# A change to a kernel

A Trainium2 kernel in Tile for eight cores. Each change is traced through the code before it is run; then its result is given, and at the end why.

## The inputs

From the reference program:

~~~python
D_MODEL = 1024
BATCH = 1
SEQ = 1024
DEPTH = 1
N_HEADS_ATTN = 8
HEAD_DIM = 64
D_ATTN = N_HEADS_ATTN * HEAD_DIM
Q_BLOCK = 128
D_SSM = D_MODEL // 2
SSM_GROUP = 16
N_SSM_GROUPS = D_SSM // SSM_GROUP
SSM_STATE = 64
DT_MIN = 1e-3
DT_MAX = 1e-1
N_EXPERT_GROUPS = 4
EXPERTS_PER_GROUP = 8
N_EXPERTS = N_EXPERT_GROUPS * EXPERTS_PER_GROUP
TOP_K = 2
D_EXPERT = D_MODEL // 4
D_IN_PROJ = 3 * D_ATTN + N_HEADS_ATTN + D_SSM + 2 * D_MODEL
EPS = 1e-6
NEG_INF = -1e30
kernel_name = "hybrid_fox_s5_hier_moe_block"
~~~

## The kernel

This version passes the check below. Parts that the changes do not touch are left out, as marked.

~~~python
import concourse.bass as bass
import concourse.tile as tile
from concourse import mybir
BF = mybir.dt.bfloat16
F16 = mybir.dt.float16
F32 = mybir.dt.float32
I32 = mybir.dt.int32
OP = mybir.AluOpType
AF = mybir.ActivationFunctionType
AX = mybir.AxisListType
CORES = ("core_a", "core_b", "hbm")
GROUPS = [list(range(8))]
EPS = 1e-6
CAP = 24
HC = CAP // 2
NS = 4 * CAP
NSL = 8 * NS
MAGIC = 12582912.0
TWO_PI = 6.283185307179586
def input_shard_spec():
    return {
        "ssm_A_re": (None, CORES, None),
        "ssm_A_im": (None, CORES, None),
        "ssm_log_dt": (None, CORES),
        "ssm_B_re": (None, CORES, None, None),
        "ssm_B_im": (None, CORES, None, None),
        "ssm_C_re": (None, CORES, None, None),
        "ssm_C_im": (None, CORES, None, None),
        "ssm_D": (None, CORES),
        "b_forget": (None, CORES),
    }
def bc(ap, axis, n):
    u = ap.unsqueeze(axis)
    shape = list(u.shape)
    shape[axis] = n
    return u.to_broadcast(shape)
def kernel(tc, ins, outs):
    nc = tc.nc
    V, A, G, PE, SY = nc.vector, nc.scalar, nc.gpsimd, nc.tensor, nc.sync
# ... lines 40 to 43 left out
    with es:
        ET = mybir.EngineType
        es.enter_context(tc.manual_schedule(engines={ET.PE, ET.Activation, ET.DVE, ET.SP, ET.Pool}))
        P = es.enter_context(tc.tile_pool(name="persist", bufs=1))
        DR = es.enter_context(tc.tile_pool(name="dram", bufs=1, space=bass.MemoryType.DRAM))
        ps_t = es.enter_context(tc.tile_pool(name="ps_t", bufs=2, space=bass.MemoryType.PSUM))
        ps_m = es.enter_context(tc.tile_pool(name="ps_m", bufs=2, space=bass.MemoryType.PSUM))
        ps_a = es.enter_context(tc.tile_pool(name="ps_a", bufs=2, space=bass.MemoryType.PSUM))
        def sb(pool, shape, dt, name, tag=None):
            return pool.tile(shape, dt, name=name, tag=tag) if tag else pool.tile(shape, dt, name=name)
        def pt(shape, dt=F32, name="pt"):
            return ps_t.tile(shape, dt, tag="t", name=name)
        def pm(shape=(128, 512), name="pm"):
            return ps_m.tile(list(shape), F32, tag="m", name=name)
        def pa(shape=(128, 2, 512), name="pa"):
            return ps_a.tile(list(shape), F32, tag="a", name=name)
        def rsq_ops(o, x, shape, name):
            t = sb(pA, shape, F32, name + "t")
            y = sb(pA, shape, F32, name + "y")
            ops = [
                lambda: V.tensor_scalar(out=t[:].bitcast(I32), in0=x.bitcast(I32), scalar1=1, scalar2=None, op0=OP.logical_shift_right),
                lambda: V.tensor_scalar(out=y[:].bitcast(I32), in0=t[:].bitcast(I32), scalar1=-1.0, scalar2=float(0x5F3759DF), op0=OP.mult, op1=OP.add),
            ]
            for it in range(2):
                ops += [
                    lambda: V.tensor_tensor(out=t[:], in0=y[:], in1=y[:], op=OP.mult),
                    lambda: V.scalar_tensor_tensor(out=t[:], in0=t[:], scalar=0.5, in1=x, op0=OP.mult, op1=OP.mult),
                    lambda it=it: V.scalar_tensor_tensor(out=o if it else y[:], in0=t[:], scalar=1.5, in1=y[:], op0=OP.subtract, op1=OP.mult),
                ]
            return ops
        def weave(*chains):
            chains = [list(c) for c in chains]
            while any(chains):
                for c in chains:
                    if c:
                        c.pop(0)()
        def rsq(o, x, shape, name):
            weave(rsq_ops(o, x, shape, name))
        w_in = ins["w_in"].rearrange("o (k p) n -> p (o k) n", p=128)
        pA_cm = tc.tile_pool(name="phA", bufs=1)
        pA = pA_cm.__enter__()
# ... lines 85 to 89 left out
            def __init__(self, dsts):
                self.cm = tc.collective(replica_groups=GROUPS, shared_outs=[d[:] for d in dsts], sems=len(dsts))
                self.c = self.cm.__enter__()
                self.n = 0
            def send(self, dst, src, **kw):
                sem = self.c.sems[self.n]
                self.n += 1
                inc = self.c.remote_dma_broadcast_einops(dst[:], src[:], remote_sem=sem, **kw)
                self.c.wait_inc(sem, inc, acquire=[dst[:]])
            def close(self):
                self.cm.__exit__(None, None, None)
# ... lines 101 to 110 left out
        are = sb(pA, [128, 4], BF, "are")
# ... lines 112 to 121 left out
        A.dma_start(out=gm[:], in_=ins["norm_mix_g"].rearrange("o (k p) -> p (o k)", p=128))
        A.dma_start(out=ldt[:], in_=ins["ssm_log_dt"][0].partition_broadcast(128))
# ... lines 124 to 171 left out
        G.affine_select(out=idf[:], in_=idf[:], compare_op=OP.not_equal, fill=1.0, base=0, pattern=[[-1, 128]], channel_multiplier=1)
        idb = sb(P, [128, 128], BF, "idb")
        idh = sb(P, [128, 128], F16, "idh")
        G.tensor_copy(out=idb[:], in_=idf[:])
# ... lines 176 to 180 left out
        G.dma_start(out=Cs[:, 0:64], in_=ins["ssm_C_re"].rearrange("o g c n -> (o g c) n"))
        G.dma_start(out=Cs[:, 64:128], in_=ins["ssm_C_im"].rearrange("o g c n -> (o g c) n"))
# ... lines 183 to 185 left out
        G.dma_start(out=dbc[:].rearrange("p g c -> p (g c)"), in_=ins["ssm_D"][0].partition_broadcast(128))
        qA = sb(pA, [67, 1024], F16, "qA")
        kA = sb(pA, [67, 1024], F16, "kA")
        qB = sb(pA, [128, 1024], F16, "qB")
        kB = sb(pA, [128, 1024], F16, "kB")
        Tq = sb(pA, [128, 8, 128], F16, "Tq")
        Tk = sb(pA, [128, 8, 128], F16, "Tk")
        Tc = sb(pA, [128, 8, 67], F16, "Tc")
        one8 = sb(pA, [128, 8], F32, "one8")
        Vt = sb(pA, [128, 8, 64], F16, "Vt")
# ... lines 196 to 200 left out
        A.copy(out=gmf[:], in_=gm[:])
        A.activation(out=dt_[:], in_=ldt[:], func=AF.Exp)
# ... lines 203 to 211 left out
        fl = sb(pA, [128, 8], F32, "fl")
        zph = {}
        def xtile(j, eng):
            tp = pt([128, 8, 128], BF, "tp")
            for k in range(8):
                PE.transpose(tp[:, k, :], xs[j // 2][:, j % 2, k * 128:(k + 1) * 128], idb[:])
            if eng is V:
                V.tensor_copy(out=xTs[:, :, :, j], in_=tp[:])
            else:
                A.copy(out=xTs[:, :, :, j], in_=tp[:])
        def zslot(j):
            if j < 4:
                return 0, j
            return j // 2 - 1, j % 2
        def zhi(j):
            g, m = zslot(j)
            if m == 0:
                zph[g] = pa((128, 4, 256), "zp") if g < 2 else pm((128, 2, 256), "zp2")
            for k in range(8):
                PE.matmul(zph[g][:, m, 0:193], xTs[:, k, :, j], whi[:, k, :], start=(k == 0), stop=False)
        def zlo(j):
            g, m = zslot(j)
            for k in range(8):
                PE.matmul(zph[g][:, m, 0:129], xTs[:, k, :, j], wlo[:, k, :], start=False, stop=(k == 7))
        def zmm(j):
            zhi(j)
            zlo(j)
        GR = ((0, 4), (4, 6), (6, 8))
        def zsq(g):
            a, b = GR[g]
            A.activation(out=sq[:, a:b, :], in_=zph[g][:, 0:b - a, 0:128], func=AF.Square)
        def zuc(g):
            a, b = GR[g]
            A.copy(out=zu[:, a:b, :], in_=zph[g][:, 0:b - a, 129:193])
        def zred(g):
            a, b = GR[g]
            V.tensor_reduce(out=ssqk[:, a:b, :], in_=sq[:, a:b, :].rearrange("p j (a d) -> p j a d", a=2), axis=AX.X, op=OP.add)
# ... lines 249 to 253 left out
        G.tensor_tensor(out=whi[:, :, 129:193], in0=wur[:], in1=bc(gm[:], 2, 64), op=OP.mult)
        V.tensor_tensor(out=wfs[:], in0=wf[:, :, 0], in1=gmf[:], op=OP.mult)
        V.tensor_copy(out=whi[:, :, 128], in_=wfs[:])
# ... lines 257 to 264 left out
        A.activation(out=junk[:], in_=xown[:], func=AF.Square, accum_out=ssn[:])
        link.send(ssa, ssn, repeat="R p f -> S p R f")
        ard = sb(pA, [128, 4], F32, "ard")
        V.tensor_tensor(out=ard[:], in0=are[:], in1=dt_[:], op=OP.mult)
        trn = sb(pA, [128, 4], F32, "trn")
        V.scalar_tensor_tensor(out=trn[:], in0=aim[:], scalar=1.0 / TWO_PI, in1=dt_[:], op0=OP.mult, op1=OP.mult)
        pw = sb(pA, [128, 4, 17], F32, "pw")
        V.tensor_tensor(out=pw[:], in0=bc(ard[:], 2, 17), in1=bc(io17[:], 1, 4), op=OP.mult)
        ph = sb(pA, [128, 4, 17], F32, "ph")
        V.tensor_tensor(out=ph[:], in0=bc(trn[:], 2, 17), in1=bc(io17[:], 1, 4), op=OP.mult)
        f8 = sb(pA, [128, 4], F32, "f8")
        f8r = sb(pA, [128, 4], F32, "f8r")
        V.tensor_scalar(out=f8[:], in0=trn[:], scalar1=8.0, scalar2=None, op0=OP.mult)
        mag = sb(pA, [128, 4, 17], F32, "mag")
        A.activation(out=mag[:], in_=pw[:], func=AF.Exp)
        def trig_args(src, n, name):
            r = sb(pA, [128, 4, n], F32, name + "r", name + "rs")
            q = sb(pA, [128, 4, n], F32, name + "q")
            a = sb(pA, [128, 4, n], F32, name + "a")
            return (r, q, a), [
                lambda: V.tensor_scalar(out=q[:], in0=src, scalar1=MAGIC, scalar2=-MAGIC, op0=OP.add, op1=OP.add),
                lambda: V.tensor_tensor(out=r[:], in0=src, in1=q[:], op=OP.subtract),
                lambda: V.scalar_tensor_tensor(out=a[:], in0=r[:], scalar=-1.0, in1=r[:], op0=OP.mult, op1=OP.min),
            ]
        def trig_act(r, q, a):
            A.activation(out=q[:], in_=r[:], func=AF.Sin, scale=TWO_PI * 0.9999999)
            A.activation(out=a[:], in_=a[:], func=AF.Sin, scale=TWO_PI, bias=hpi[:])
            return q, a
# ... lines 293 to 299 left out
        ph2 = sb(pA, [128, 4, 128], F32, "ph2", "ph2")
        G.tensor_tensor(out=ph2[:], in0=bc(f8[:], 2, 128), in1=bc(io128[:], 1, 4), op=OP.mult)
        sn, cs = trig_act(*tg)
        zlo(0)
        xtile(2, V)
        tw, tw_ops = trig_args(ph2[:], 128, "tw")
        zmm(1)
        xtile(3, A)
        den = sb(pA, [128, 4], F32, "den")
        t4 = sb(pA, [128, 4], F32, "t4")
        weave(tw_ops, [
            lambda: V.tensor_tensor(out=den[:], in0=are[:], in1=are[:], op=OP.mult),
            lambda: V.tensor_tensor(out=t4[:], in0=aim[:], in1=aim[:], op=OP.mult),
# ... lines 313 to 315 left out
        SIN, COS = trig_act(*tw)
        A.preload_act_table_set("natural_log_exp_and_others")
        A.mul(B2[0:64], B2[0:64], -1.0)
        Pr = sb(pA, [128, 4, 17], F32, "Pr")
        Pi = sb(pA, [128, 4, 17], F32, "Pi")
        G.tensor_tensor(out=Pr[:], in0=mag[:], in1=cs[:], op=OP.mult)
        G.tensor_tensor(out=Pi[:], in0=mag[:], in1=sn[:], op=OP.mult)
# ... lines 323 to 327 left out
        wim = sb(pA, [128, 4], F32, "wim")
        G.tensor_scalar(out=a1[:], in0=Pr[:, :, 1], scalar1=-1.0, scalar2=None, op0=OP.add)
        G.tensor_tensor(out=t5[:], in0=Pi[:, :, 1], in1=aim[:], op=OP.mult)
        G.tensor_tensor(out=t6[:], in0=Pi[:, :, 1], in1=are[:], op=OP.mult)
        G.tensor_tensor(out=t4[:], in0=a1[:], in1=are[:], op=OP.mult)
        G.tensor_tensor(out=t7[:], in0=a1[:], in1=aim[:], op=OP.mult)
        G.tensor_tensor(out=t4[:], in0=t4[:], in1=t5[:], op=OP.add)
        G.tensor_tensor(out=t6[:], in0=t6[:], in1=t7[:], op=OP.subtract)
        G.tensor_tensor(out=wre[:], in0=t4[:], in1=den[:], op=OP.mult)
        G.tensor_tensor(out=wim[:], in0=t6[:], in1=den[:], op=OP.mult)
# ... lines 338 to 342 left out
        G.tensor_tensor(out=Er[:], in0=Pr[:, :, 9:17], in1=wreb, op=OP.mult)
        G.tensor_tensor(out=e1[:], in0=Pi[:, :, 9:17], in1=wimb, op=OP.mult)
        G.tensor_tensor(out=Ei[:], in0=Pr[:, :, 9:17], in1=wimb, op=OP.mult)
        G.tensor_tensor(out=e2_[:], in0=Pi[:, :, 9:17], in1=wreb, op=OP.mult)
        G.tensor_tensor(out=Er[:], in0=Er[:], in1=e1[:], op=OP.subtract)
        G.tensor_tensor(out=Ei[:], in0=Ei[:], in1=e2_[:], op=OP.add)
        def cplx(o, r, i, x1, x2, op, n, name):
            ta = sb(pA, [128, 4, n, 16], F32, name, "cxa")
            tb = sb(pA, [128, 4, n, 16], F32, name + "b", "cxb")
            G.tensor_tensor(out=ta[:], in0=bc(r, 3, 16), in1=bc(x1, 2, n), op=OP.mult)
            G.tensor_tensor(out=tb[:], in0=bc(i, 3, 16), in1=bc(x2, 2, n), op=OP.mult)
            G.tensor_tensor(
                out=o.rearrange("p g n c -> p g (n c)"),
                in0=ta[:].rearrange("p g n c -> p g (n c)"),
                in1=tb[:].rearrange("p g n c -> p g (n c)"), op=op)
        tri = sb(P, [128, 128], F32, "tri")
        G.memset(tri[:], 1.0)
        G.affine_select(out=tri[:], in_=tri[:], compare_op=OP.is_gt, fill=0.0, base=0, pattern=[[1, 128]], channel_multiplier=-1)
        G.tensor_copy(out=idh[:], in_=idf[:])
        Bpow = sb(pA, [128, 4, 8, 16], F16, "Bpow")
        cplx(Bpow[:], Er[:], Ei[:], B1[:], B2[:], OP.add, 8, "bt")
        Bsh = sb(pA, [128, 4, 240], F16, "Bsh")
        G.memset(Bsh[:], 0.0)
        G.tensor_copy(out=Bsh[:, :, 112:128], in_=Bpow[:, :, 7, :])
        zmm(2)
        xtile(4, V)
# ... lines 369 to 372 left out
        Cn = sb(pA, [64, 2, 128], BF, "Cn")
        A.copy(out=Cn[:, 0, 0:64], in_=Cs[:, 0:64])
        A.mul(Cn[:, 0, 64:128], Cs[:, 64:128], -1.0)
        A.mul(Cn[:, 1, 0:64], Cs[:, 64:128], -1.0)
        A.mul(Cn[:, 1, 64:128], Cs[:, 0:64], -1.0)
        sel = sb(pA, [128, 8], F32, "sel")
        sel16 = sb(pA, [128, 16], F32, "sel16")
        V.tensor_reduce(out=sel[:], in_=idf[:].rearrange("p (b a) -> p b a", a=16), axis=AX.X, op=OP.add)
        V.tensor_reduce(out=sel16[:], in_=idf[:].rearrange("p (b a) -> p a b", a=16), axis=AX.X, op=OP.add)
        bff = sb(pA, [128, 1], F32, "bff")
        V.tensor_copy(out=bff[:], in_=bf_[:])
        gqk = sb(pA, [128, 64], F32, "gqk")
        V.scalar_tensor_tensor(out=gqk[:], in0=gq[:], scalar=0.125, in1=gk[:], op0=OP.mult, op1=OP.mult)
        msx = sb(pA, [128, 8], F32, "msx")
        emsx = sb(pA, [128, 8], F32, "emsx")
        rstd = sb(pA, [128, 8], F32, "rstd")
        qk = sb(pA, [128, 8, 2, 64], F32, "qk")
        rqk = sb(pA, [128, 8, 2], F32, "rqk")
        def nat(ap):
            return ap.rearrange("p (c j) -> p j c", j=8)
        def qk_stat(a, b):
            hs = slice(a, b)
            return [lambda: V.scalar_tensor_tensor(out=ssqk[:, hs], in0=ssqk[:, hs], scalar=1.0 / 64, in1=bc(emsx[:, hs], 2, 2), op0=OP.mult, op1=OP.add)] + rsq_ops(rqk[:, hs, :], ssqk[:, hs, :], [128, b - a, 2], "rq%d" % a)
        def qk_apply(a, b, gs):
            hs = slice(a, b)
            def kpart(g):
                c, d = GR[g]
                V.tensor_tensor(out=qk[:, c:d, 1], in0=zph[g][:, 0:d - c, 64:128], in1=bc(rqk[:, c:d, 1], 2, 64), op=OP.mult)
                if d == b:
                    A.copy(out=Tk[:, hs, 64:128], in_=qk[:, hs, 1])
            def qpart(g, j):
                V.scalar_tensor_tensor(out=qk[:, j, 0], in0=zph[g][:, j - GR[g][0], 0:64], scalar=rqk[:, j, 0:1], in1=gqk[:], op0=OP.mult, op1=OP.mult)
                if j == b - 1:
                    A.copy(out=Tq[:, hs, 0:64], in_=qk[:, hs, 0])
            return [lambda g=g: kpart(g) for g in gs] + [lambda g=g, j=j: qpart(g, j) for g in gs for j in range(*GR[g])] + [
                lambda: V.tensor_tensor(out=Tk[:, hs, 0:64], in0=qk[:, hs, 1], in1=Tk[:, hs, 64:128], op=OP.subtract),
                lambda: V.tensor_tensor(out=Tq[:, hs, 64:128], in0=qk[:, hs, 0], in1=Tq[:, hs, 0:64], op=OP.subtract),
            ]
        def qk_ka(h, name):
            ka = pt([64, 4, 128], F16, name)
            for j in range(4):
                PE.transpose(ka[:, j, :], Tk[:, 4 * h + j, 64:128], idh[:])
            return ka
        def qk_tqk(h, name):
            t = pm((128, 512), name)[:].bitcast(F16).rearrange("p (a j n) -> p a j n", a=2, j=4)
            for a, src in ((0, Tq), (1, Tk)):
                for j in range(4):
                    PE.transpose(t[:, a, j, :], src[:, 4 * h + j, :], idh[:])
            return t[:, 0], t[:, 1]
        V.tensor_scalar(out=msx[:], in0=ssa[:, :, 0], scalar1=1.0 / 1024, scalar2=EPS, op0=OP.mult, op1=OP.add)
        weave(rsq_ops(rstd[:], msx[:], [128, 8], "rt"), [
            lambda: V.tensor_scalar(out=emsx[:], in0=msx[:], scalar1=EPS, scalar2=None, op0=OP.mult)])
        zmm(4)
        xtile(6, V)
        zred(0)
        Rx = sb(pA, [128, 16, 8], F32, "Rx")
        V.tensor_tensor(out=Rx[:], in0=bc(sel16[:], 2, 8), in1=bc(rstd[:], 1, 16), op=OP.mult)
        xtile(7, A)
        zmm(5)
        cp = pm((128, 2, 128), "cp")
        cpb = cp[:].rearrange("p a n -> p (a n)").bitcast(BF)
        for i in range(2):
            PE.transpose(cpb[:, 64 * i:64 * i + 64], Cn[:, i, :], idb[0:64, 0:64])
        Y12 = sb(pA, [128, 2, 4, 16], F32, "Y12")
        A.copy(out=Y12[:].rearrange("p a g c -> p (a g c)"), in_=cpb[:, 0:128])
        Cpow = sb(pA, [128, 4, 9, 16], F16, "Cpow")
        cplx(Cpow[:], Pr[:, :, 0:9], Pi[:, :, 0:9], Y12[:, 0], Y12[:, 1], OP.add, 9, "ct")
        for k in range(5):
            A.mul(wvg[:, k, :], wvr[:, k, :], gmf[:, k:k + 1])
        rtok = sb(pA, [128, 8], F32, "rtok")
        rtp = pm((128, 8), "rtp")
        PE.matmul(rtp[:], Rx[:].rearrange("p a j -> p (a j)"), sel[:], start=True, stop=True)
        weave(qk_stat(0, 4), [
            lambda: V.tensor_tensor(out=fl[:, 0:4], in0=zph[0][:, :, 128], in1=rstd[:, 0:4], op=OP.mult),
        ] + [lambda k=k: V.tensor_scalar(out=wvg[:, k, :], in0=wvr[:, k, :], scalar1=gmf[:, k:k + 1], scalar2=None, op0=OP.mult) for k in range(5, 8)])
        weave(qk_apply(0, 4, [0]))
        zsq(1)
        zuc(1)
        V.tensor_copy(out=rtok[:], in_=rtp[:])
        zred(1)
        zmm(6)
        btp = pt([128, 4, 128], F16, "btp")
        for g in range(4):
            PE.transpose(btp[:, g, :], Bpow[:, g].rearrange("p j c -> p (j c)"), idh[:])
        V.tensor_tensor(out=fl[:, 4:6], in0=zph[1][:, 0:2, 128], in1=rstd[:, 4:6], op=OP.mult)
        zmm(7)
        zsq(2)
        zuc(2)
        VC = sb(pA, [128, 4, 129], F16, "VC")
        VS = sb(pA, [128, 4, 129], F16, "VS")
        uP = sb(pA, [128, 4, 8, 16], F16, "uP")
        G.tensor_tensor(
            out=uP[:].rearrange("p g j c -> p j g c"),
            in0=zu[:].rearrange("p j (g c) -> p j g c", g=4),
            in1=bc(bc(rstd[:], 2, 4), 3, 16), op=OP.mult)
        mkq = sb(P, [128, 128], BF, "mkq")
        G.memset(mkq[:], 0.0)
        G.affine_select(out=mkq[:], in_=mkq[:], compare_op=OP.is_ge, fill=-1e30, base=0, pattern=[[-1, 128]], channel_multiplier=1)
        mkk = sb(P, [128, 128], BF, "mkk")
        G.memset(mkk[:], 0.0)
        G.affine_select(out=mkk[:], in_=mkk[:], compare_op=OP.is_ge, fill=-1e30, base=0, pattern=[[1, 128]], channel_multiplier=-1)
        dia = sb(pA, [128, 4, 128], F16, "dia")
        G.tensor_tensor(out=dia[:].rearrange("p g (j c) -> p g j c", c=16), in0=bc(idf[:].rearrange("p (j c) -> p j c", c=16), 1, 4), in1=bc(dbc[:], 2, 8), op=OP.mult)
        rho = sb(pA, [128, 4, 128], F32, "rho")
        G.tensor_copy(out=rho[:], in_=bc(mag[:, :, 8], 2, 128))
        G.memset(rho[:, :, 0:1], 0.0)
        G.memset(VC[:, :, 0:1], 0.0)
        G.memset(VS[:, :, 0:1], 0.0)
        fa = sb(pA, [128, 8], F32, "fa")
        V.tensor_tensor(out=fl[:, 6:8], in0=zph[2][:, :, 128], in1=rstd[:, 6:8], op=OP.mult)
        V.tensor_scalar(out=fl[:], in0=fl[:], scalar1=bff[:], scalar2=None, op0=OP.add)
        V.scalar_tensor_tensor(out=fa[:], in0=fl[:], scalar=-1.0, in1=fl[:], op0=OP.mult, op1=OP.min)
        zred(2)
        A.activation(out=fa[:], in_=fa[:], func=AF.Exp)
        A.activation(out=fa[:], in_=fa[:], func=AF.Ln, bias=1.0)
        cc = sb(pA, [128, 8], F32, "cc")
        def vgates(i, vg, ks=range(8)):
            for k in ks:
                PE.matmul(vg, xT[:, k, i * 128:(i + 1) * 128], wvg[:, k, :], start=(k == 0), stop=(k == 7))
        def vgout(i, vg):
            A.activation(out=Tg_s[:, i].rearrange("p a n -> p (a n)"), in_=vg[:, 0:256], func=AF.Tanh, scale=grt[:, i:i + 1])
            V.tensor_scalar(out=Vt[:, i], in0=vg[:, 256:320], scalar1=rtok[:, i:i + 1], scalar2=None, op0=OP.mult)
        Tg_s = sb(P, [128, 8, 2, 128], F16, "Tg_s")
        grt = sb(pA, [128, 8], F32, "grt")
        vg01 = pa(name="vg01")
        vgates(0, vg01[:, 0, 0:320])
        ka0 = qk_ka(0, "ka0")
        tq0, tk0 = qk_tqk(0, "tqk0")
        A.copy(out=nat(kA[0:64, :])[:, 0:4], in_=ka0[:])
        A.copy(out=nat(qA[0:64, :])[:, 0:4], in_=tq0[0:64])
        A.copy(out=nat(kB[:])[:, 0:4], in_=tk0)
        vgates(1, vg01[:, 1, 0:320], range(3))
        cpx = pt((128, 2), F32, "cpx")
        cex = sb(pA, [128, 1], F32, "cex")
        cr = sb(pA, [128, 8], F32, "cr")
        weave(qk_stat(4, 8), [
            lambda: V.tensor_scalar(out=fl[:], in0=fl[:], scalar1=0.0, scalar2=None, op0=OP.min),
            lambda: V.tensor_tensor(out=fa[:], in0=fa[:], in1=fl[:], op=OP.subtract),
            lambda: V.tensor_tensor_scan(out=cc[:], data0=one8[:], data1=fa[:], initial=0.0, op0=OP.mult, op1=OP.add),
        ])
        PE.matmul(cpx[:, 0:1], tri[:], cc[:, 7:8], start=True, stop=True)
        up = pt([128, 4, 128], F16, "up")
        for g in range(4):
            PE.transpose(up[:, g, :], uP[:, g].rearrange("p j c -> p (j c)"), idh[:])
        vgates(1, vg01[:, 1, 0:320], range(3, 8))
        U = sb(pA, [128, 4, 128], F16, "U")
        A.copy(out=U[:], in_=up[:])
        weave(qk_apply(4, 8, [1, 2]), [
            lambda: V.tensor_copy(out=cex[:], in_=cpx[:, 0:1]),
            lambda: V.tensor_scalar(out=cc[:], in0=cc[:], scalar1=cex[:], scalar2=1.0 / 16, op0=OP.add, op1=OP.mult),
            lambda: V.tensor_copy(out=Tc[:, :, 64], in_=cc[:]),
            lambda: V.tensor_tensor(out=cr[:], in0=cc[:], in1=Tc[:, :, 64], op=OP.subtract),
            lambda: V.tensor_copy(out=Tc[:, :, 65], in_=cr[:]),
            lambda: V.tensor_tensor(out=Tc[:, :, 66], in0=cr[:], in1=Tc[:, :, 65], op=OP.subtract),
            lambda: V.tensor_copy(out=nat(qB[:])[:, 0:4], in_=tq0),
            lambda: V.tensor_scalar(out=grt[:], in0=rtok[:], scalar1=0.5, scalar2=None, op0=OP.mult),
        ])
        BT = sb(pA, [128, 4, 128], F16, "BT")
        BT2 = sb(pA, [128, 4, 128], F16, "BT2")
        A.copy(out=BT[:], in_=btp[:])
        A.copy(out=BT2[:, :, 0:64], in_=btp[:, :, 64:128])
        A.mul(BT2[:, :, 64:128], btp[:, :, 0:64], -1.0)
        tcc = pt([67, 8, 128], F16, "tcc")
        for j in range(8):
            PE.transpose(tcc[:, j, :], Tc[:, j, :], idh[:])
        A.copy(out=nat(kA[64:67, :]), in_=tcc[64:67])
        ka1 = qk_ka(1, "ka1")
        tq1, tk1 = qk_tqk(1, "tqk1")
        V.tensor_copy(out=nat(kA[0:64, :])[:, 4:8], in_=ka1[:])
        A.copy(out=nat(qA[0:64, :])[:, 4:8], in_=tq1[0:64])
        V.tensor_copy(out=nat(qB[:])[:, 4:8], in_=tq1)
        A.copy(out=nat(kB[:])[:, 4:8], in_=tk1)
        in1p = pm((128, 4, 128), "in1p")
        for g in range(4):
            PE.matmul(in1p[:, g, :], BT[:, g, :], U[:, g, :], start=True, stop=True)
        in1s = sb(pA, [128, 4, 128], F32, "in1s", "ph2")
        A.copy(out=in1s[:], in_=in1p[:])
        in2p = pt((128, 4, 128), F32, "in2p")
        for g in range(4):
            PE.matmul(in2p[:, g, :], BT2[:, g, :], U[:, g, :], start=True, stop=True)
        in2s = sb(pA, [128, 4, 128], F32, "in2s", "twrs")
        A.copy(out=in2s[:], in_=in2p[:])
        A.preload_act_table_set("exp_and_others")
        vgout(0, vg01[:, 0, 0:320])
        vgout(1, vg01[:, 1, 0:320])
        mx = sb(pA, [128, 8], F32, "mx")
        rs = sb(pA, [128, 8], F32, "rs")
        rl = sb(pA, [128, 8], F32, "rl")
        Pq = [sb(pA, [128, 1024], F16, "Pq%d" % i, "xs%d" % i) for i in range(2)]
        PT = [sb(pA, [128, 8, 128], F16, "PT%d" % i, "xs%d" % (2 + i)) for i in range(2)]
        o_s = sb(P, [128, 8, 64], F16, "o_s")
# ... lines 564 to 566 left out
        def att_lp(i):
            lp = pa(name="lp")
            lpf = lp[:].rearrange("p a b -> p (a b)")
            n = (i + 1) * 128
            qs = slice(i * 128, n)
            for c0 in range(0, n, 512):
                c1 = min(n, c0 + 512)
                last = c1 == n
                PE.matmul(lpf[:, c0:c1], qA[:, qs], kA[:, c0:c1], start=True, stop=False)
                PE.matmul(lpf[:, c0:c1], qB[:, qs], kB[:, c0:c1], start=False, stop=not last)
                if last:
                    PE.matmul(lpf[:, qs], idb[:], mkq[:], start=False, stop=True)
            V.tensor_reduce(out=mx[:, i:i + 1], in_=lpf[:, 0:n], axis=AX.X, op=OP.max, negate=True)
            A.activation(out=Pq[i % 2][:, 0:n], in_=lpf[:, 0:n], func=AF.Exp, bias=mx[:, i:i + 1], accum_out=rs[:, i:i + 1])
        def att_tr(i):
            tp = pt([128, 8, 128], F16, "ptp")
            for j in range(i + 1):
                PE.transpose(tp[:, j, :], Pq[i % 2][:, j * 128:(j + 1) * 128], idh[:])
            if i % 2:
                V.tensor_copy(out=PT[i % 2][:, 0:i + 1], in_=tp[:, 0:i + 1])
            else:
                A.copy(out=PT[i % 2][:, 0:i + 1], in_=tp[:, 0:i + 1])
        def att_pv(i):
            op_ = pm((128, 64), "op_")
            for j in range(i + 1):
                PE.matmul(op_[:], PT[i % 2][:, j, :], Vt[:, j, :], start=(j == 0), stop=(j == i))
            V.reciprocal(out=rl[:, i:i + 1], in_=rs[:, i:i + 1])
            V.tensor_scalar(out=o_s[:, i, :], in0=op_[:], scalar1=rl[:, i:i + 1], scalar2=None, op0=OP.mult)
        def vstep(i):
            vg = pm((128, 320), "vg")
            vgates(i, vg[:])
            vgout(i, vg)
        MT = sb(pA, [128, 4, 128], F16, "MT")
        m12 = sb(pA, [128, 2, 4, 128], F32, "m12", "sq")
        m1, m2 = m12[:, 0], m12[:, 1]
        ys_s = sb(P, [128, 8, 64], F16, "ys_s")
        G.tensor_tensor(out=m1, in0=in1s[:], in1=COS[:], op=OP.mult)
        G.tensor_tensor(out=m2, in0=in2s[:], in1=SIN[:], op=OP.mult)
        G.tensor_tensor(out=m1, in0=m1, in1=m2, op=OP.add)
        Cpow2 = sb(pA, [128, 4, 8, 16], F16, "Cpow2")
        cplx(Cpow2[:], Pr[:, :, 1:9], Pi[:, :, 1:9], Y12[:, 1], Y12[:, 0], OP.subtract, 8, "c2t")
        def ssm_scan():
            V.tensor_tensor_scan(out=m2.rearrange("p g k -> p (g k)"), data0=rho[:].rearrange("p g k -> p (g k)"), data1=m1.rearrange("p g k -> p (g k)"), initial=0.0, op0=OP.mult, op1=OP.add)
            G.tensor_tensor(out=VS[:, :, 1:129], in0=m2, in1=SIN[:], op=OP.mult)
            V.tensor_tensor(out=VC[:, :, 1:129], in0=m2, in1=COS[:], op=OP.mult)
        def ssm_mt():
            mtp = pm((128, 4, 128), "mtp")
            for g in range(4):
                for j in range(8):
                    PE.matmul(mtp[:, g, j * 16:128], Bsh[:, g, 112 - 16 * j:240 - 16 * j], Cpow[:, g, 0:8 - j, :].rearrange("p d c -> p (d c)"), start=(j == 0), stop=False)
                PE.matmul(mtp[:, g, :], idh[:], dia[:, g, :], start=False, stop=True)
            A.copy(out=MT[:], in_=mtp[:])
        def ssm_y():
            yp = pm((128, 4, 128), "yp")
            for g in range(4):
                PE.matmul(yp[:, g, :], U[:, g, :], MT[:, g, :], start=True, stop=False)
                PE.matmul(yp[:, g, :], VC[:, g, 0:128], Cpow[:, g, 1:9, :].rearrange("p d c -> p (d c)"), start=False, stop=False)
                PE.matmul(yp[:, g, :], VS[:, g, 0:128], Cpow2[:, g].rearrange("p d c -> p (d c)"), start=False, stop=True)
            A.copy(out=y0[:], in_=yp[:].rearrange("p g k -> p (g k)"))
        def ssm_g1():
            V.tensor_tensor(out=y1[:], in0=y0[:], in1=y0[:], op=OP.mult)
            V.tensor_scalar(out=y1[:], in0=y1[:], scalar1=0.044715, scalar2=1.0, op0=OP.mult, op1=OP.add)
            V.tensor_tensor(out=y1[:], in0=y1[:], in1=y0[:], op=OP.mult)
            A.activation(out=y1[:], in_=y1[:], func=AF.Tanh, scale=0.7978845608028654)
        def ssm_g2():
            for g in range(4):
                gs = slice(128 * g, 128 * g + 128)
                V.scalar_tensor_tensor(out=ys_s[:, :, 16 * g:16 * g + 16], in0=y1[:, gs].rearrange("p (j c) -> p j c", j=8), scalar=1.0, in1=y0[:, gs].rearrange("p (j c) -> p j c", j=8), op0=OP.add, op1=OP.mult)
            link.send(ys, ys_s, rearrange="R (S a) j c -> S (a j) R c")
        att_lp(0)
        att_lp(1)
        vstep(2)
        att_tr(0)
        att_lp(2)
        ssm_scan()
        vstep(3)
        att_tr(1)
        att_pv(0)
        att_lp(3)
        ssm_mt()
        att_tr(2)
        att_pv(1)
        att_lp(4)
        ssm_y()
        vstep(4)
        att_tr(3)
        att_pv(2)
        att_lp(5)
        ssm_g1()
        vstep(5)
        att_tr(4)
        att_pv(3)
        att_lp(6)
        ssm_g2()
        vstep(6)
        att_tr(5)
        att_pv(4)
        att_lp(7)
        vstep(7)
        link.send(Tg, Tg_s, rearrange="R p S a t -> S p R a t")
        att_tr(6)
        att_pv(5)
        ysf = ys[:].rearrange("p r c -> p (r c)")
        glu = sb(pA, [128, 3, 4, 128], F16, "glu", "whi")
        ysT, ys2T = glu[:, 0], glu[:, 1]
        ys2 = glu[:, 2].rearrange("p k n -> p (k n)")
        t0 = pt([128, 4, 128], F16, "t0")
        for k in range(4):
            PE.transpose(t0[:, k, :], ysf[:, k * 128:(k + 1) * 128], idh[:])
        V.tensor_copy(out=ysT, in_=t0[:])
        att_tr(7)
        att_pv(6)
        glp = pm((128, 512), "glp")
        for k in range(4):
            PE.matmul(glp[:], ysT[:, k, :], wglu[:, k, :], start=(k == 0), stop=(k == 3))
        glt = sb(pA, [128, 512], F32, "glt", "xown")
        A.activation(out=glt[:], in_=glp[:], func=AF.Tanh, scale=0.25)
        att_pv(7)
        link.send(ya, o_s, rearrange="R p S f -> S p R f")
        V.scalar_tensor_tensor(out=ys2, in0=glt[:], scalar=1.0, in1=ysf, op0=OP.add, op1=OP.mult)
        trih = sb(P, [128, 128], F16, "trih")
        G.tensor_copy(out=trih[:], in_=tri[:])
        iocap = sb(P, [128, CAP], F16, "iocap")
        G.iota(iocap[:], pattern=[[1, CAP]], base=0, channel_multiplier=0, allow_small_or_imprecise_dtypes=True)
        hold = DR.tile([1, 64], F16, name="hold")
        SY.dma_start(out=hold[:], in_=ya[0:1, 0, :])
# ... lines 693 to 701 left out
        G.tensor_tensor(out=wrf[:], in0=wr[:], in1=bc(gfT[:], 2, 36), op=OP.mult)
        G.tensor_copy(out=wrc[:, :, 0:36], in_=wrf[:])
        G.tensor_tensor(out=wrc[:, :, 36:72], in0=wrf[:], in1=wrc[:, :, 0:36], op=OP.subtract)
        t1 = pt([128, 4, 128], F16, "t1")
        for k in range(4):
            PE.transpose(t1[:, k, :], ys2[:, k * 128:(k + 1) * 128], idh[:])
        V.tensor_scalar(out=ys2T, in0=t1[:], scalar1=0.25, scalar2=None, op0=OP.mult)
        Tgc = sb(pA, [128, 2, 8, 128], F16, "Tgc", "wvr")
        for a in (1, 0):
            tgp = pm((128, 512), "tgp")[:].bitcast(F16).rearrange("p (r n) -> p r n", r=8)
            for r in range(8):
                PE.transpose(tgp[:, r, :], Tg[:, r, a, :], idh[:])
            A.copy(out=Tgc[:, a], in_=tgp)
        mixS = sb(pA, [128, 8, 128], F16, "mixS", "junk")
        mixA = sb(pA, [128, 8, 128], F16, "mixA", "wlo")
        yaT = sb(pA, [128, 4, 128], F16, "yaT", "wqk")
        yaf = ya[:].rearrange("p r c -> p (r c)")
        pps = pa((128, 8, 128), "pps")
        for c in range(8):
            for k in range(4):
                PE.matmul(pps[:, c, :], wps[:, k, c * 128:(c + 1) * 128], ys2T[:, k, :], start=(k == 0), stop=(k == 3))
        t2 = pt([128, 4, 128], F16, "t2")
        for k in range(4):
            PE.transpose(t2[:, k, :], yaf[:, k * 128:(k + 1) * 128], idh[:])
        V.tensor_copy(out=yaT[:], in_=t2[:])
        V.scalar_tensor_tensor(out=mixS[:], in0=Tgc[:, 1], scalar=1.0, in1=pps[:], op0=OP.add, op1=OP.mult)
        for h in range(2):
            hs = slice(4 * h, 4 * h + 4)
            ppa = pm((128, 4, 128), "ppa")
            for c in range(4):
                for k in range(4):
                    PE.matmul(ppa[:, c, :], wpa[:, k, (4 * h + c) * 128:(4 * h + c + 1) * 128], yaT[:, k, :], start=(k == 0), stop=(k == 3))
            V.scalar_tensor_tensor(out=mixA[:, hs], in0=Tgc[:, 0, hs], scalar=1.0, in1=ppa[:], op0=OP.add, op1=OP.mult)
            V.tensor_tensor(out=mixA[:, hs], in0=mixA[:, hs], in1=mixS[:, hs], op=OP.add)
        xop = [pt((128, 512), F32, "xop%d" % h) for h in range(2)]
        for kh in range(2):
            for h in range(2):
                for k in range(4 * kh, 4 * kh + 4):
                    PE.matmul(xop[h][:], mixA[:, k, :], wout[:, k, h * 512:(h + 1) * 512], start=(k == 0), stop=(k == 7))
        pA_cm.__exit__(None, None, None)
        pC = es.enter_context(tc.tile_pool(name="phC", bufs=1))
        pA = pC
        FIN = [sb(pC, [128, 8, 512], BF, "FIN%d" % i) for i in range(2)]
        YR = [sb(pC, [NS, 8, 512], BF, "YR%d" % i) for i in range(2)]
        XR = [sb(pC, [128, 8, 4, NS], F16, "XR%d" % i) for i in range(2)]
# ... lines 747 to 751 left out
        XH = sb(pC, [128, 8, 128], F16, "XH", "mixS")
        XL = sb(pC, [128, 8, 128], F16, "XL", "mixA")
        xnf = jxx[:, 2:4, :].rearrange("p a n -> p (a n)")
        xn16 = sb(pC, [128, 1024], F16, "xn16")
        xnp = [pm((128, 4, 128), "xnp%d" % h) for h in range(2)]
        r2 = sb(pC, [128, 1], F32, "r2")
        r2s = sb(pC, [128, 1], F32, "r2s")
# ... lines 759 to 765 left out
        G.tensor_tensor(out=xnf, in0=x2[:], in1=gfb[:], op=OP.mult)
        V.tensor_tensor(out=XL[:, 0:4], in0=xnp[0][:], in1=XH[:, 0:4], op=OP.subtract)
        V.tensor_tensor(out=r2s[:], in0=ss2[:, 0:1], in1=ss2[:, 1:2], op=OP.add)
        V.tensor_scalar(out=r2s[:], in0=r2s[:], scalar1=1.0 / 1024, scalar2=EPS, op0=OP.mult, op1=OP.add)
# ... lines 770 to 776 left out
        L = sb(pC, [128, 36], F32, "L")
        L1 = sb(pC, [128, 36], F32, "L1")
        V.scalar_tensor_tensor(out=L1[:], in0=rp[:, 36:72], scalar=r2[:], in1=br[:], op0=OP.mult, op1=OP.add)
        V.scalar_tensor_tensor(out=L[:], in0=rp[:, 0:36], scalar=r2[:], in1=L1[:], op0=OP.mult, op1=OP.add)
        gmx = sb(pC, [128, 1], F32, "gmx")
        V.tensor_reduce(out=gmx[:], in_=L[:, 0:4], axis=AX.X, op=OP.max)
        gn = sb(pC, [128, 4], F32, "gn")
        gn2 = sb(pC, [128, 4], F32, "gn2")
        V.tensor_scalar(out=gn[:], in0=L[:, 0:4], scalar1=gmx[:], scalar2=None, op0=OP.subtract)
        ge = sb(pC, [128, 4], F32, "ge")
        gsum = sb(pC, [128, 1], F32, "gsum")
        A.activation(out=ge[:], in_=gn[:], func=AF.Exp, accum_out=gsum[:])
        V.tensor_scalar(out=gn2[:], in0=gn[:], scalar1=0.0, scalar2=-1e30, op0=OP.not_equal, op1=OP.mult)
        Em = sb(pC, [128, 32], F32, "Em")
        V.tensor_tensor(out=Em[:].rearrange("p (g e) -> p g e", g=4), in0=L[:, 4:36].rearrange("p (g e) -> p g e", g=4), in1=bc(gn2[:], 2, 8), op=OP.add)
        m8 = sb(pC, [128, 8], F32, "m8")
        V.max(out=m8[:], in_=Em[:])
        M = sb(pC, [128, 32], F16, "M")
# ... lines 795 to 811 left out
        XD = [sb(pC, [128, 8, 4, NS], F16, "XD%d" % i) for i in range(2)]
# ... lines 813 to 831 left out
        NT = 8 * CAP
        NB = 8 * HC
# ... lines 834 to 837 left out
        def gate_up(e, kb):
            if kb == 0:
                gus[e] = pa(name="gu")
            gu = gus[e]
            for k in range(4 * kb, 4 * kb + 4):
                rhs = XR[k // 4][:, :, k % 4, e * CAP:(e + 1) * CAP].rearrange("p r (s q) -> p s r q", s=2)
                for a, w in ((0, wg), (1, wu)):
                    for f in range(2):
                        PE.matmul(gu[:, a, f * NT:(f + 1) * NT], w[:, e, k, f * 128:(f + 1) * 128], rhs, start=(k == 0 and f == 0), stop=(k == 7 and f == 1), skip_group_check=True)
        def act_h(e):
            gu = gus[e]
            th = pC.tile([128, 2 * NT], F32, tag="th", name="th", bufs=2)
            A.activation(out=th[:], in_=gu[:, 0, 0:2 * NT], func=AF.Tanh, scale=0.5)
            V.scalar_tensor_tensor(out=th[:], in0=th[:], scalar=1.0, in1=gu[:, 0, 0:2 * NT], op0=OP.add, op1=OP.mult)
            V.tensor_tensor(out=hT[:, e].rearrange("p f t -> p (f t)"), in0=th[:], in1=gu[:, 1, 0:2 * NT], op=OP.mult)
        def down(h, e):
            for s in range(2):
                yq = pm((NB, 512), "yq") if s == 0 else pt((NB, 512), F32, "yq")
                for f in range(2):
                    PE.matmul(yq[:], hT[:, e, f, s * NB:(s + 1) * NB], wd[:, e, f, h * 512:(h + 1) * 512], start=(f == 0), stop=(f == 1))
                if s == 0:
                    V.tensor_copy(out=Yb[h][:, 2 * e + s, :], in_=yq[:])
                else:
                    A.copy(out=Yb[h][:, 2 * e + s, :], in_=yq[:])
        def ret(h):
            link.send(YR[h], Yb[h], rearrange="R (S s) b n -> S (b s) R n")
# ... lines 864 to 869 left out
        PW = sb(pC, [128, 32, CAP], F16, "PW")
        V.tensor_tensor(out=PW[:], in0=Pm[:], in1=bc(Wh[:], 2, CAP), op=OP.mult)
        QT = sb(pC, [NS, 8, 128], F16, "QT")
# ... lines 873 to 899 left out
~~~

## The check

Each version is built for the chip and then run in the instruction-level simulator with its race detector on. The run must end, and the outputs must be finite and agree with the reference within bounds. A version can fail by a data race, a semaphore race, a deadlock, NaN or inf, wrong values, a read of memory that it has not written, or a refusal by the build. The simulator fills memory that was never written with NaN and refuses most reads of bytes that still belong to an earlier tile. Tile gives a tile its slot at its first write; tiles of one tag take their slots in the order in which the code first writes them, while other ready work may be reordered; a deadlock over slots is found when the kernel is built.

## Change 1, to the kernel above

~~~diff
--- before.py
+++ after.py
@@ -393,7 +393,7 @@
         def qk_stat(a, b):
             hs = slice(a, b)
             return [lambda: V.scalar_tensor_tensor(out=ssqk[:, hs], in0=ssqk[:, hs], scalar=1.0 / 64, in1=bc(emsx[:, hs], 2, 2), op0=OP.mult, op1=OP.add)] + rsq_ops(rqk[:, hs, :], ssqk[:, hs, :], [128, b - a, 2], "rq%d" % a)
-        def qk_apply(a, b, gs):
+        def qk_apply(a, b, gs, mid=lambda: None):
             hs = slice(a, b)
             def kpart(g):
                 c, d = GR[g]
@@ -403,6 +403,7 @@
             def qpart(g, j):
                 V.scalar_tensor_tensor(out=qk[:, j, 0], in0=zph[g][:, j - GR[g][0], 0:64], scalar=rqk[:, j, 0:1], in1=gqk[:], op0=OP.mult, op1=OP.mult)
                 if j == b - 1:
+                    mid()
                     A.copy(out=Tq[:, hs, 0:64], in_=qk[:, hs, 0])
             return [lambda g=g: kpart(g) for g in gs] + [lambda g=g, j=j: qpart(g, j) for g in gs for j in range(*GR[g])] + [
                 lambda: V.tensor_tensor(out=Tk[:, hs, 0:64], in0=qk[:, hs, 1], in1=Tk[:, hs, 64:128], op=OP.subtract),
@@ -446,16 +447,15 @@
             lambda: V.tensor_tensor(out=fl[:, 0:4], in0=zph[0][:, :, 128], in1=rstd[:, 0:4], op=OP.mult),
         ] + [lambda k=k: V.tensor_scalar(out=wvg[:, k, :], in0=wvr[:, k, :], scalar1=gmf[:, k:k + 1], scalar2=None, op0=OP.mult) for k in range(5, 8)])
         weave(qk_apply(0, 4, [0]))
+        V.tensor_tensor(out=fl[:, 4:6], in0=zph[1][:, 0:2, 128], in1=rstd[:, 4:6], op=OP.mult)
         zsq(1)
         zuc(1)
         V.tensor_copy(out=rtok[:], in_=rtp[:])
         zred(1)
         zmm(6)
-        btp = pt([128, 4, 128], F16, "btp")
-        for g in range(4):
-            PE.transpose(btp[:, g, :], Bpow[:, g].rearrange("p j c -> p (j c)"), idh[:])
-        V.tensor_tensor(out=fl[:, 4:6], in0=zph[1][:, 0:2, 128], in1=rstd[:, 4:6], op=OP.mult)
         zmm(7)
+        fa = sb(pA, [128, 8], F32, "fa")
+        V.tensor_tensor(out=fl[:, 6:8], in0=zph[2][:, :, 128], in1=rstd[:, 6:8], op=OP.mult)
         zsq(2)
         zuc(2)
         VC = sb(pA, [128, 4, 129], F16, "VC")
@@ -478,8 +478,6 @@
         G.memset(rho[:, :, 0:1], 0.0)
         G.memset(VC[:, :, 0:1], 0.0)
         G.memset(VS[:, :, 0:1], 0.0)
-        fa = sb(pA, [128, 8], F32, "fa")
-        V.tensor_tensor(out=fl[:, 6:8], in0=zph[2][:, :, 128], in1=rstd[:, 6:8], op=OP.mult)
         V.tensor_scalar(out=fl[:], in0=fl[:], scalar1=bff[:], scalar2=None, op0=OP.add)
         V.scalar_tensor_tensor(out=fa[:], in0=fl[:], scalar=-1.0, in1=fl[:], op0=OP.mult, op1=OP.min)
         zred(2)
@@ -490,71 +488,67 @@
             for k in ks:
                 PE.matmul(vg, xT[:, k, i * 128:(i + 1) * 128], wvg[:, k, :], start=(k == 0), stop=(k == 7))
         def vgout(i, vg):
+            V.tensor_scalar(out=Vt[:, i], in0=vg[:, 256:320], scalar1=rtok[:, i:i + 1], scalar2=None, op0=OP.mult)
             A.activation(out=Tg_s[:, i].rearrange("p a n -> p (a n)"), in_=vg[:, 0:256], func=AF.Tanh, scale=grt[:, i:i + 1])
-            V.tensor_scalar(out=Vt[:, i], in0=vg[:, 256:320], scalar1=rtok[:, i:i + 1], scalar2=None, op0=OP.mult)
         Tg_s = sb(P, [128, 8, 2, 128], F16, "Tg_s")
         grt = sb(pA, [128, 8], F32, "grt")
-        vg01 = pa(name="vg01")
-        vgates(0, vg01[:, 0, 0:320])
+        V.tensor_scalar(out=grt[:], in0=rtok[:], scalar1=0.5, scalar2=None, op0=OP.mult)
+        A.preload_act_table_set("exp_and_others")
+        vg0 = pa((128, 320), "vg0")
+        vgates(0, vg0[:])
         ka0 = qk_ka(0, "ka0")
         tq0, tk0 = qk_tqk(0, "tqk0")
-        A.copy(out=nat(kA[0:64, :])[:, 0:4], in_=ka0[:])
-        A.copy(out=nat(qA[0:64, :])[:, 0:4], in_=tq0[0:64])
-        A.copy(out=nat(kB[:])[:, 0:4], in_=tk0)
-        vgates(1, vg01[:, 1, 0:320], range(3))
+        vg1 = pm((128, 320), "vg1")
+        vgates(1, vg1[:], range(3))
         cpx = pt((128, 2), F32, "cpx")
         cex = sb(pA, [128, 1], F32, "cex")
         cr = sb(pA, [128, 8], F32, "cr")
+        A.copy(out=nat(kA[0:64, :])[:, 0:4], in_=ka0[:])
+        def skip():
+            pass
         weave(qk_stat(4, 8), [
             lambda: V.tensor_scalar(out=fl[:], in0=fl[:], scalar1=0.0, scalar2=None, op0=OP.min),
             lambda: V.tensor_tensor(out=fa[:], in0=fa[:], in1=fl[:], op=OP.subtract),
             lambda: V.tensor_tensor_scan(out=cc[:], data0=one8[:], data1=fa[:], initial=0.0, op0=OP.mult, op1=OP.add),
-        ])
-        PE.matmul(cpx[:, 0:1], tri[:], cc[:, 7:8], start=True, stop=True)
-        up = pt([128, 4, 128], F16, "up")
-        for g in range(4):
-            PE.transpose(up[:, g, :], uP[:, g].rearrange("p j c -> p (j c)"), idh[:])
-        vgates(1, vg01[:, 1, 0:320], range(3, 8))
-        U = sb(pA, [128, 4, 128], F16, "U")
-        A.copy(out=U[:], in_=up[:])
-        weave(qk_apply(4, 8, [1, 2]), [
+            lambda: PE.matmul(cpx[:, 0:1], tri[:], cc[:, 7:8], start=True, stop=True),
+            skip,
             lambda: V.tensor_copy(out=cex[:], in_=cpx[:, 0:1]),
             lambda: V.tensor_scalar(out=cc[:], in0=cc[:], scalar1=cex[:], scalar2=1.0 / 16, op0=OP.add, op1=OP.mult),
             lambda: V.tensor_copy(out=Tc[:, :, 64], in_=cc[:]),
             lambda: V.tensor_tensor(out=cr[:], in0=cc[:], in1=Tc[:, :, 64], op=OP.subtract),
             lambda: V.tensor_copy(out=Tc[:, :, 65], in_=cr[:]),
             lambda: V.tensor_tensor(out=Tc[:, :, 66], in0=cr[:], in1=Tc[:, :, 65], op=OP.subtract),
-            lambda: V.tensor_copy(out=nat(qB[:])[:, 0:4], in_=tq0),
-            lambda: V.tensor_scalar(out=grt[:], in0=rtok[:], scalar1=0.5, scalar2=None, op0=OP.mult),
         ])
-        BT = sb(pA, [128, 4, 128], F16, "BT")
-        BT2 = sb(pA, [128, 4, 128], F16, "BT2")
-        A.copy(out=BT[:], in_=btp[:])
-        A.copy(out=BT2[:, :, 0:64], in_=btp[:, :, 64:128])
-        A.mul(BT2[:, :, 64:128], btp[:, :, 0:64], -1.0)
+        vgates(1, vg1[:], range(3, 8))
+        vgout(0, vg0[:])
+        weave(qk_apply(4, 8, [1, 2], lambda: A.copy(out=nat(qA[0:64, :])[:, 0:4], in_=tq0[0:64])))
+        vgout(1, vg1[:])
         tcc = pt([67, 8, 128], F16, "tcc")
         for j in range(8):
             PE.transpose(tcc[:, j, :], Tc[:, j, :], idh[:])
         A.copy(out=nat(kA[64:67, :]), in_=tcc[64:67])
         ka1 = qk_ka(1, "ka1")
-        tq1, tk1 = qk_tqk(1, "tqk1")
+        V.tensor_copy(out=nat(qB[:])[:, 0:4], in_=tq0)
+        A.copy(out=nat(kB[:])[:, 0:4], in_=tk0)
+        t1 = pm((128, 256), "tq1")
+        tq1 = t1[:].bitcast(F16).rearrange("p (j n) -> p j n", j=4)
+        for j in range(4):
+            PE.transpose(tq1[:, j, :], Tq[:, 4 + j, :], idh[:])
+        t2 = pm((128, 256), "tk1")
+        tk1 = t2[:].bitcast(F16).rearrange("p (j n) -> p j n", j=4)
+        for j in range(4):
+            PE.transpose(tk1[:, j, :], Tk[:, 4 + j, :], idh[:])
         V.tensor_copy(out=nat(kA[0:64, :])[:, 4:8], in_=ka1[:])
         A.copy(out=nat(qA[0:64, :])[:, 4:8], in_=tq1[0:64])
-        V.tensor_copy(out=nat(qB[:])[:, 4:8], in_=tq1)
-        A.copy(out=nat(kB[:])[:, 4:8], in_=tk1)
-        in1p = pm((128, 4, 128), "in1p")
+        A.copy(out=nat(qB[:])[:, 4:8], in_=tq1)
+        V.tensor_copy(out=nat(kB[:])[:, 4:8], in_=tk1)
+        up = pt([128, 4, 128], F16, "up")
         for g in range(4):
-            PE.matmul(in1p[:, g, :], BT[:, g, :], U[:, g, :], start=True, stop=True)
-        in1s = sb(pA, [128, 4, 128], F32, "in1s", "ph2")
-        A.copy(out=in1s[:], in_=in1p[:])
-        in2p = pt((128, 4, 128), F32, "in2p")
-        for g in range(4):
-            PE.matmul(in2p[:, g, :], BT2[:, g, :], U[:, g, :], start=True, stop=True)
-        in2s = sb(pA, [128, 4, 128], F32, "in2s", "twrs")
-        A.copy(out=in2s[:], in_=in2p[:])
-        A.preload_act_table_set("exp_and_others")
-        vgout(0, vg01[:, 0, 0:320])
-        vgout(1, vg01[:, 1, 0:320])
+            PE.transpose(up[:, g, :], uP[:, g].rearrange("p j c -> p (j c)"), idh[:])
+        BT = sb(pA, [128, 4, 128], F16, "BT")
+        BT2 = sb(pA, [128, 4, 128], F16, "BT2")
+        U = sb(pA, [128, 4, 128], F16, "U")
+        V.tensor_copy(out=U[:], in_=up[:])
         mx = sb(pA, [128, 8], F32, "mx")
         rs = sb(pA, [128, 8], F32, "rs")
         rl = sb(pA, [128, 8], F32, "rl")
@@ -600,9 +594,6 @@
         m12 = sb(pA, [128, 2, 4, 128], F32, "m12", "sq")
         m1, m2 = m12[:, 0], m12[:, 1]
         ys_s = sb(P, [128, 8, 64], F16, "ys_s")
-        G.tensor_tensor(out=m1, in0=in1s[:], in1=COS[:], op=OP.mult)
-        G.tensor_tensor(out=m2, in0=in2s[:], in1=SIN[:], op=OP.mult)
-        G.tensor_tensor(out=m1, in0=m1, in1=m2, op=OP.add)
         Cpow2 = sb(pA, [128, 4, 8, 16], F16, "Cpow2")
         cplx(Cpow2[:], Pr[:, :, 1:9], Pi[:, :, 1:9], Y12[:, 1], Y12[:, 0], OP.subtract, 8, "c2t")
         def ssm_scan():
@@ -633,38 +624,69 @@
                 gs = slice(128 * g, 128 * g + 128)
                 V.scalar_tensor_tensor(out=ys_s[:, :, 16 * g:16 * g + 16], in0=y1[:, gs].rearrange("p (j c) -> p j c", j=8), scalar=1.0, in1=y0[:, gs].rearrange("p (j c) -> p j c", j=8), op0=OP.add, op1=OP.mult)
             link.send(ys, ys_s, rearrange="R (S a) j c -> S (a j) R c")
+        vgs = {}
+        def vg_mm(i):
+            vgs[i] = pm((128, 320), "vg")
+            vgates(i, vgs[i][:])
+        def vg_out(i):
+            vgout(i, vgs[i][:])
         att_lp(0)
         att_lp(1)
-        vstep(2)
+        btp = pt([128, 4, 128], F16, "btp")
+        for g in range(4):
+            PE.transpose(btp[:, g, :], Bpow[:, g].rearrange("p j c -> p (j c)"), idh[:])
+        A.copy(out=BT[:], in_=btp[:])
+        A.copy(out=BT2[:, :, 0:64], in_=btp[:, :, 64:128])
+        A.mul(BT2[:, :, 64:128], btp[:, :, 0:64], -1.0)
+        vg_mm(2)
         att_tr(0)
+        vg_out(2)
+        in1p = pm((128, 4, 128), "in1p")
+        for g in range(4):
+            PE.matmul(in1p[:, g, :], BT[:, g, :], U[:, g, :], start=True, stop=True)
+        in1s = sb(pA, [128, 4, 128], F32, "in1s", "ph2")
+        A.copy(out=in1s[:], in_=in1p[:])
+        in2p = pt((128, 4, 128), F32, "in2p")
+        for g in range(4):
+            PE.matmul(in2p[:, g, :], BT2[:, g, :], U[:, g, :], start=True, stop=True)
+        in2s = sb(pA, [128, 4, 128], F32, "in2s", "twrs")
+        V.tensor_copy(out=in2s[:], in_=in2p[:])
+        G.tensor_tensor(out=m1, in0=in1s[:], in1=COS[:], op=OP.mult)
+        G.tensor_tensor(out=m2, in0=in2s[:], in1=SIN[:], op=OP.mult)
+        G.tensor_tensor(out=m1, in0=m1, in1=m2, op=OP.add)
         att_lp(2)
-        ssm_scan()
-        vstep(3)
+        vg_mm(3)
         att_tr(1)
+        vg_out(3)
         att_pv(0)
         att_lp(3)
-        ssm_mt()
+        vg_mm(4)
         att_tr(2)
+        vg_out(4)
+        ssm_scan()
         att_pv(1)
         att_lp(4)
-        ssm_y()
-        vstep(4)
+        ssm_mt()
         att_tr(3)
         att_pv(2)
         att_lp(5)
+        ssm_y()
+        vg_mm(5)
+        att_tr(4)
         ssm_g1()
-        vstep(5)
-        att_tr(4)
+        vg_out(5)
         att_pv(3)
         att_lp(6)
+        vg_mm(6)
+        att_tr(5)
         ssm_g2()
-        vstep(6)
-        att_tr(5)
+        vg_out(6)
         att_pv(4)
         att_lp(7)
-        vstep(7)
+        vg_mm(7)
+        att_tr(6)
+        vg_out(7)
         link.send(Tg, Tg_s, rearrange="R p S a t -> S p R a t")
-        att_tr(6)
         att_pv(5)
         ysf = ys[:].rearrange("p r c -> p (r c)")
         glu = sb(pA, [128, 3, 4, 128], F16, "glu", "whi")
~~~

### Trace

1. The diff, hunk by hunk.
 - `qk_apply` gains `mid`, called before the `Tq` copy of the last j.
 - `fl[:, 4:6]` moves ahead of `zsq(1)`. `btp` and its transposes (tag t) leave this place. `fa` and `fl[:, 6:8]` move up behind `zmm(7)`.
 - `vgout` swaps its two instructions. `grt` moves up, as does the table preload. `vg01` (tag a, two banks) becomes `vg0` in tag a and `vg1` in tag m, each [128, 320] F32, 1280 bytes, one bank of data.
 - The `kA` copy moves behind `vgates(1, ..., range(3))`. The `cpx` matmul and the `cex`/`cc`/`Tc` chain enter the `qk_stat(4, 8)` weave. The first-half `qA` copy becomes `mid`; the `qB` and `kB` copies go behind `ka1`.
 - `tqk1` splits into `t1` and `t2`, both tag m, [128, 256] F32. `up`, `BT`, `BT2`, `U`, `in1p`, `in2p`, `in1s`, `in2s` and the Pool products move later.
 - `vstep` gives way to `vg_mm`/`vg_out`, with the attention and SSM calls reordered.

2. `fl` and `fa`. `fl[:, 4:6]` reads `zph[1]` column 128, written by `zhi(4)` and `zhi(5)`, both earlier in the code. `fl[:, 6:8]` reads `zph[2]` after `zmm(7)`. Both reach `fl` before the `bff` addition, and `rstd` exists by then. Nothing is read unwritten.

3. `grt` reads `rtok`, which `V.tensor_copy(out=rtok[:], in_=rtp[:])` wrote earlier on VectorE. Its own readers are the Tanh activations in `vgout`, all later. The preload stands after the `Exp` and `Ln` of `fa`. What follows on ScalarE includes copies, Tanh and Exp, and the Trainium skill lists tanh in `exp_and_others`, so the set fits these.

4. Tag m, which has `bufs=2`. First writes in code order around the change: `cp`, `rtp`, `zp2` (by `zhi(6)`, since `zslot(6)` gives g = 2 and m = 0), `tqk0`, `vg1`, `t1`, `t2`, `vg` for i = 2, `in1p`. `zp2` takes the slot freed by `cp` after the `Y12` copy. `tqk0` takes the slot freed by `rtp` after the `rtok` copy. So at `vg1` the two slots hold `zp2` and `tqk0`.

5. Can either be free when PE reaches `vgates(1, vg1[:], range(3))`? The readers of `zp2` are `zsq(2)`, `zuc(2)`, `fl[:, 6:8]`, and then `kpart(2)`, `qpart(2, 6)` and `qpart(2, 7)` of `qk_apply(4, 8, [1, 2], ...)`. That call comes after the `qk_stat` weave and after `vgout(0, vg0[:])`. The readers of `tqk0` are the `qA` copy in `mid`, called in `qpart(2, 7)`, and the `qB` and `kB` copies behind `ka1`. Both tiles are therefore freed only once `qk_apply(4, 8)` has run, so the first matmul into `vg1` must wait for it.

6. A wait for a later reader is not by itself fatal. In the earlier text `up` waits for `cpx`, whose reader `cex` is later in the code but needs nothing behind `up` on PE. Does `qk_apply(4, 8)` need anything behind `vg1` on PE? The new weave on VectorE runs chain 1 (one statistic, then eight `rsq_ops`) against chain 2. Trip 1: statistic and `fl` minimum. Trip 2: shift and `fa`. Trip 3: mult/add and the scan into `cc`. Trip 4: a chain 1 op, then `PE.matmul(cpx[:, 0:1], ...)`. Trip 5: an op and `skip`. Trip 6: an op, then `V.tensor_copy(out=cex[:], in_=cpx[:, 0:1])`. Trips 7 to 9 hold the last three `rsq_ops`, the ninth writing `rqk`.

7. VectorE at trip 6 waits for the `cpx` matmul. On PE the order is `vgates(0)`, `qk_ka(0)`, `qk_tqk(0)`, `vgates(1, ..., range(3))`, then `cpx`. PE stands at the first `vg1` matmul, which waits for `zp2` or `tqk0`. These wait for `kpart(2)` and `qpart` on VectorE, which stand behind `cex`. The cycle is `vg1` → `qk_apply(4, 8)` → `cex` → `cpx` → `vg1`.

8. Could reordering break it? By data alone, `cpx` does not need `vg1`, and `rqk` does not need `cex`; a scheduler lifting either would escape. The kernel, however, enters `tc.manual_schedule(engines={ET.PE, ET.Activation, ET.DVE, ET.SP, ET.Pool})`, naming all five engines, which points to streams kept as written. At run time, the Trainium skill says VectorE is strict FIFO and matmuls stay in program order, with only weight loads pulled ahead. Within the written order, the cycle has no exit.

9. In the earlier version, `vg01` sat in tag a, where `zph[0]` had already been freed by `qk_apply(0, 4)`, and the next tag m tile after `tqk0` was `tqk1`, placed behind `qk_apply(4, 8)`. The move of `vg1` to tag m is what introduces the wait.

10. The remaining tag m tiles. `t1` and `t2` stand behind `vgout(1)`, `qB` and `kB`, so they would find slots. Each bitcast gives 512 F16, matching 4 × 128. `in1p` waits for the `t1`/`t2` generation, whose copies precede it.

11. Tag t and the rest. `btp`, `ptp` of i = 0, `in2p`: the `BT` and `BT2` reads precede `in2p`. `m1` and `m2` are written by Pool before `ssm_scan`, and `U` by VectorE before `in1p`. `ssm_scan` and `ssm_mt` precede `ssm_y`, and `vg_out(7)` precedes the `Tg` send. `Vt[:, 0]` is written well before `att_pv(0)`. The later reuse of the names `t1` and `t2` rebinds them after their last use here.

12. Weighing. The slot cycle at `vg1` is met before any other changed data could go wrong, and is certain while PE and VectorE keep the written order. The residual doubt is whether the scheduler may lift `cpx` over `vg1`. The forecast is a deadlock over the two tag m slots, found when the kernel is built.

Verdict before the run: it deadlocks (chance of passing: 10 in 100).

### Result

The version deadlocked.

~~~text
concourse.bass_interp.DeadlockException: Deadlock detected!
Tile vg1_702 (needed by I-703, InstMatmult from kernel.py::489) is waiting for a slot of tag 'm' of pool 'ps_m' (bufs=2); all of that tag's slots are held by tqk0_693, zp2_611.
If the tiles on a line above must be live at the same time, raise bufs= for their tag or give some of them another tag.
Core 0, ins I-704, InstMatmult from kernel.py::489 deadlocked waiting for instruction I-703, InstMatmult from kernel.py::489 to start in instruction I-704
Core 0, ins I-705, InstMatmult from kernel.py::489 deadlocked waiting for instruction I-704, InstMatmult from kernel.py::489 to start in instruction I-705
Core 0, ins I-719, InstMatmult from kernel.py::513 deadlocked waiting for instruction I-705, InstMatmult from kernel.py::489 to start in instruction I-719
Core 0, ins I-722, InstTensorCopy from kernel.py::515 deadlocked waiting for instruction I-719, InstMatmult from kernel.py::513 to complete in instruction I-722
Core 0, ins I-723, InstTensorTensor from kernel.py::69 deadlocked waiting for instruction I-722, InstTensorCopy from kernel.py::515 to start in instruction I-723
Core 0, ins I-724, InstTensorScalarPtr from kernel.py::516 deadlocked waiting for instruction I-722, InstTensorCopy from kernel.py::515 to complete in instruction I-724
Core 0, ins I-724, InstTensorScalarPtr from kernel.py::516 deadlocked waiting for instruction I-719, InstMatmult from kernel.py::513 to complete in instruction I-724
Core 0, ins I-724, InstTensorScalarPtr from kernel.py::516 deadlocked waiting for instruction I-723, InstTensorTensor from kernel.py::69 to start in instruction I-724
Core 0, ins I-725, InstTensorScalarPtr from kernel.py::70 deadlocked waiting for instruction I-723, InstTensorTensor from kernel.py::69 to complete in instruction I-725
Core 0, ins I-725, InstTensorScalarPtr from kernel.py::70 deadlocked waiting for instructio
~~~

## Trying a fix

Step 7 found this fault: vg1_702, written by I-703, needs a tag m slot while tqk0_693 and zp2_611 hold both. PE queues the cpx matmul I-719 behind it, and VectorE's cex copy I-722 waits there. One two-bank tag a tile supplies space without moving work.

~~~diff
--- before.py
+++ after.py
@@ -495,10 +495,9 @@
         V.tensor_scalar(out=grt[:], in0=rtok[:], scalar1=0.5, scalar2=None, op0=OP.mult)
         A.preload_act_table_set("exp_and_others")
-        vg0 = pa((128, 320), "vg0")
-        vgates(0, vg0[:])
+        vg01 = pa(name="vg01")
+        vgates(0, vg01[:, 0, 0:320])
         ka0 = qk_ka(0, "ka0")
         tq0, tk0 = qk_tqk(0, "tqk0")
-        vg1 = pm((128, 320), "vg1")
-        vgates(1, vg1[:], range(3))
+        vgates(1, vg01[:, 1, 0:320], range(3))
         cpx = pt((128, 2), F32, "cpx")
         cex = sb(pA, [128, 1], F32, "cex")
@@ -520,8 +519,8 @@
             lambda: V.tensor_tensor(out=Tc[:, :, 66], in0=cr[:], in1=Tc[:, :, 65], op=OP.subtract),
         ])
-        vgates(1, vg1[:], range(3, 8))
-        vgout(0, vg0[:])
+        vgates(1, vg01[:, 1, 0:320], range(3, 8))
+        vgout(0, vg01[:, 0, 0:320])
         weave(qk_apply(4, 8, [1, 2], lambda: A.copy(out=nat(qA[0:64, :])[:, 0:4], in_=tq0[0:64])))
-        vgout(1, vg1[:])
+        vgout(1, vg01[:, 1, 0:320])
         tcc = pt([67, 8, 128], F16, "tcc")
         for j in range(8):
~~~

vg01 takes the tag a slot that zph[0] has left, so PE reaches cpx without qk_apply(4, 8). The two halves lie in separate banks, and PSUM grows by no bank. The first two att_lp tiles follow the last reads of zph[1] and vg01. In tag m, t1 and t2 follow the readers of zp2 and tqk0. The remaining risk is a later fault in the reordered SSM work, including tiles on left-out lines. Chance of passing: 86 in 100.

The patched version passed the check.

The pass bears out the cause: with `vg01` in tag `a` the build ends and the check finds nothing else, though the patched version was not run on a chip. It cures the fault, with no extra waits put in. It gives up the split into `vg0` and `vg1`, so `vg01` frees its slot only after `vgout(1, ...)`. Another place, untested, would be both `vg1` matmul groups behind the `qk_stat(4, 8)` weave, which holds the `cpx` matmul.

## Why change 1 failed

The rule, from the message and the code: when every slot of its tag is held, a tile gets one only after the last access, read or write, to an earlier holder, and here the order within an engine is kept. So at least one holder must have no reader or writer that depends on the waiting write or on work queued behind it; here both holders had such readers. Before the change, the tag `m` tile after `tqk0` was `tqk1`, and its first write stood behind `qk_apply(4, 8, [1, 2], ...)` in the code.

On a chip. The build stops while the instructions are being ordered, so no program exists and nothing reaches a chip.

The trace in hindsight. The forecast was right. Steps 5 to 7 decided it: the holders `zp2` and `tqk0`, and the links from `vg1` through `cpx` to `cex`, are those printed. Step 6 recounts correctly: nine operations in chain 1, `cpx` on trip 4, `cex` on trip 6.

Step 11 names only a stretch of the tag `t` order, "`btp`, `ptp` of i = 0, `in2p`"; within that stretch it holds. Step 3's list of what follows on ScalarE leaves out `A.mul(BT2[:, :, 64:128], btp[:, :, 0:64], -1.0)`, which has no part in the deadlock.

Step 8 is wrong that lifting `rqk` alone would escape: `kpart(2)` and the `qpart` calls, which read `zp2`, would still stand behind `cex` on VectorE.

The doubt of steps 8 and 12, whether the scheduler "may lift `cpx` over `vg1`", is settled: the message has the `cpx` matmul waiting for the third `vg1` matmul to start. The reading of `tc.manual_schedule` was a guess from a printed name; the message bears it out for PE and VectorE. Step 9's account of `vg01` in tag `a` agrees with the patched version, which passed.

To carry over. When a PSUM tile moves to another tag, list that tag's current holders and their last readers or writers. Then check that for at least one holder no reader or writer needs the moved tile's first write or work queued behind it, either itself or through an instruction ahead of it on its own engine.
